# A change to a kernel

A Trainium2 kernel in raw Bass. Each change is traced through the code before it is run; then its result is given, and at the end why.

## The inputs

From the reference program:

~~~python
D_MODEL = 1024
BATCH = 1
SEQ = 256
DEPTH = 2
SSM_GROUP = 16
SSM_GROUPS = 32
SSM_WIDTH = SSM_GROUP * SSM_GROUPS
SSM_STATE = 64
N_HEADS = 8
HEAD_DIM = 64
V_DIM = 2 * HEAD_DIM
QK_WIDTH = N_HEADS * 2 * HEAD_DIM
ATTN_WIDTH = N_HEADS * V_DIM
Q_BLOCK = 128
ROPE_THETA = 10000.0
IN_COLS = SSM_WIDTH + 2 * QK_WIDTH + ATTN_WIDTH + 2 * D_MODEL
SPLITS = [SSM_WIDTH,
          SSM_WIDTH + QK_WIDTH,
          SSM_WIDTH + 2 * QK_WIDTH,
          SSM_WIDTH + 2 * QK_WIDTH + ATTN_WIDTH,
          SSM_WIDTH + 2 * QK_WIDTH + ATTN_WIDTH + D_MODEL]
D_FF = 2816
N_EXPERTS = 8
TOP_K = 2
N_DENSE = (DEPTH + 1) // 2
N_MOE = DEPTH // 2
EPS = 1e-6
SUBLN_EPS = 1e-5
kernel_name = 'hybrid_s5_diffattn_moe_trunk'
~~~

The reference program's inputs, by name, type and shape:

~~~text
x: float32 [1, 256, 1024]
positions: int32 [1, 256]
mix_norm: float32 [2, 1024]
w_in: float32 [2, 1024, 5632]
ssm_lambda_re: float32 [2, 32, 64]
ssm_lambda_im: float32 [2, 32, 64]
ssm_log_dt: float32 [2, 32]
ssm_b_re: float32 [2, 32, 64, 16]
ssm_b_im: float32 [2, 32, 64, 16]
ssm_c_re: float32 [2, 32, 16, 64]
ssm_c_im: float32 [2, 32, 16, 64]
ssm_d: float32 [2, 32, 16]
w_glu: float32 [2, 512, 512]
b_glu: float32 [2, 512]
lambda_q1: float32 [2, 64]
lambda_k1: float32 [2, 64]
lambda_q2: float32 [2, 64]
lambda_k2: float32 [2, 64]
subln: float32 [2, 128]
w_proj_ssm: float32 [2, 512, 1024]
w_proj_attn: float32 [2, 1024, 1024]
w_out: float32 [2, 1024, 1024]
ffn_norm: float32 [2, 1024]
dense_w_gate: float32 [1, 1024, 2816]
dense_w_up: float32 [1, 1024, 2816]
dense_w_down: float32 [1, 2816, 1024]
router_w: float32 [1, 1024, 8]
moe_w_gate: float32 [1, 8, 1024, 2816]
moe_w_up: float32 [1, 8, 1024, 2816]
moe_w_down: float32 [1, 8, 2816, 1024]
final_norm: float32 [1024]
~~~

## The kernel

This version passes the check below. Parts that the changes do not touch are left out, as marked.

~~~python
import math
from contextlib import ExitStack
import numpy as np
import concourse.bass as bass
from concourse import mybir
F32 = mybir.dt.float32
F32R = mybir.dt.float32r
BF16 = mybir.dt.bfloat16
I32 = mybir.dt.int32
U32 = mybir.dt.uint32
ALU = mybir.AluOpType
ACT = mybir.ActivationFunctionType
AX_X = mybir.AxisListType.X
P = 128
SEQ, D, DEPTH = 256, 1024, 2
NT = SEQ // P
KD = D // P
GROUPS, GCH, STATE = 32, 16, 64
PAIRS = GROUPS * STATE // P
SSM_W = GROUPS * GCH
CT = SSM_W // P
LAGS = 4
BLK = SEQ // LAGS
QUADS = PAIRS // 4
HEADS, HD = 8, 64
SCALE = HD ** -0.5
FF, EXPERTS = 2816, 8
FB = 256
NJ = FF // FB
EPS, SUB_EPS = 1e-6, 1e-5
DOUBLINGS = [1 << n for n in range(6)]
PROLOGUE = 0
NEG = -1.0e30
MAX_ROUNDS = EXPERTS + 3
TWO_PI_HI, TWO_PI_MID = 6.28125, 0.0019350051879882812
TWO_PI_LO = 2 * math.pi - TWO_PI_HI - TWO_PI_MID
ROUND = 12582912.0
PI_IN = 3.1415925
SLOT = 2048
SEG = 33
NRAW, NW, AHEAD = 4, 3, 2
RAW_POS = [i % 4 if i < 24 else (i - 24) % 3 for i in range(SEG)]
RAW_USES = [RAW_POS.count(p) for p in range(NRAW)]
GROUP_BLOCK = 512
BLOCK_COUNT = 18
U_BLOCK, GLU, GA1, PS0, PA0, WO0 = 0, 10, 11, 12, 14, 16
PAIR_OF = [0, 1, 0, 1, 0, 1, 0, 0, 0, 3, 0, 3, 0, 3, 1, 0, 3, 1]
LATE_SLOTS = [(GLU, 0, 1), (GA1, 0, 2), (GA1, 1, 2), (PA0, 0, 2), (PS0, 0, 1), (PS0 + 1, 0, 1), (PA0, 1, 2),
              (PA0 + 1, 0, 2), (PA0 + 1, 1, 2), (WO0, 0, 2), (WO0 + 1, 0, 2), (WO0, 1, 2), (WO0 + 1, 1, 2)]
EVAC_BY_ACT = {0, 5, 6, 7, 8, 9, 10, 11}
ACCA_L = 2 * len(EVAC_BY_ACT)
ACCV_L = 2 * (BLOCK_COUNT - len(EVAC_BY_ACT))
def slot_block(i):
    if i < 20:
        return i // 2, i % 2, 2
    return LATE_SLOTS[i - 20]
BU_AT = {7: 0, 9: 1, 11: 2, 13: 3}
STATES_AT = {s + 1: b for s, b in BU_AT.items()}
# ... lines 59 to 66 stand in the diff
def lam_init(l):
    return 0.8 - 0.6 * math.exp(-0.3 * l)
FFN_SLOTS = [("g", 0), ("u", 0)]
for _j in range(NJ - 1):
    FFN_SLOTS += [("g", _j + 1), ("u", _j + 1), ("d", _j)]
FFN_SLOTS += [("d", NJ - 1)]
FFN_AT = {what: i for i, what in enumerate(FFN_SLOTS)}
NB = 6
ROUND_SLOTS = [(w, 0, h) for w in "gu" for h in range(2)]
ROUND_SLOTS += [("g", 1, 0), ("g", 1, 1), ("u", 1, 0), ("u", 1, 1)]
for _j in range(2, NB - 1):
    ROUND_SLOTS += [("g", _j, 0), ("d", 2 * _j - 4, 0), ("g", _j, 1), ("d", 2 * _j - 3, 0), ("u", _j, 0), ("u", _j, 1)]
ROUND_SLOTS += [("g", NB - 1, 0), ("u", NB - 1, 0)] + [("d", _m, 0) for _m in range(2 * NB - 6, NJ)]
ROUND_AT = {what: i for i, what in enumerate(ROUND_SLOTS)}
LAST_UP = [ROUND_AT["u", j, 1 if j < NB - 1 else 0] for j in range(NB)]
SCATTERS = [(0, 0, 6), (0, 1, 7), (1, 0, 0), (1, 1, 1)]
NR, RAHEAD = 5, 3
LOADED = NR + RAHEAD
ROUND_POS = [i % 5 if i < 25 else (i - 25) % 4 for i in range(SEG)]
ROUND_USES = [ROUND_POS.count(p) for p in range(NR)]
COLUMN_ARRAYS = [
    ("b_glu", DEPTH * CT, lambda a: by_chunk(a["b_glu"][:, SSM_ORDER], CT)),
    ("ssm_d", DEPTH * PAIRS, lambda a: lag_rows(a["ssm_d"])),
    ("lam_re", DEPTH * PAIRS, lambda a: by_chunk(a["ssm_lambda_re"], PAIRS)),
    ("lam_im", DEPTH * PAIRS, lambda a: by_chunk(a["ssm_lambda_im"], PAIRS)),
    ("log_dt", DEPTH * PAIRS, lambda a: np.repeat(a["ssm_log_dt"].reshape(DEPTH, PAIRS, 2).transpose(2, 0, 1), STATE, 0)),
    ("subln", DEPTH, lambda a: a["subln"].transpose(1, 0)),
    ("positions", NT, lambda a: np.ascontiguousarray(a["positions"].reshape(NT, P).transpose(1, 0)).view(np.float32)),
    ("inv_freq", HD // 2, lambda a: np.repeat(inv_freq(), P, 0)),
]
COL_AT = {n: sum(k for _, k, _ in COLUMN_ARRAYS[:i]) for i, (n, _, _) in enumerate(COLUMN_ARRAYS)}
COLUMNS = sum(k for _, k, _ in COLUMN_ARRAYS)
def before_in(pos, i):
    for back in range(i - 1, i - 1 - SEG, -1):
        if pos[back % SEG] == pos[i]:
            return back
def mixer_mid(l, s):
    todo = list(SETUP_MID.get(s, [])) if l == 0 else []
# ... lines 105 to 113 left out
def mixer_tail(l, s):
    todo = list(SETUP_TAIL.get(s, [])) if l == 0 else []
# ... lines 116 to 127 left out
for _l in range(DEPTH):
    TR += [(_l, "h1", g) for g in range(4)]
    for _s in range(SEG):
        for _w, _h in mixer_mid(_l, _s) + mixer_tail(_l, _s):
            if _w in ("wT", "o", "oT", "bT", "tT"):
# ... lines 133 to 144 left out
def trunk(nc, t):
    ctx = ExitStack()
    with ctx:
        here = [(nc.sbuf_base + 63) // 64 * 64]
        def at(name, shape, dt, addr):
            return nc.alloc_sbuf_tensor_at(name, list(shape), dt, offset=addr)
# ... lines 151 to 208 left out
        lamP = sb("lambda_powers", [P, 2, LAGS + 1, DEPTH * PAIRS])
        lamC = lamP[:, :, 1:LAGS + 1, :]
        gP = sb("zoh_powers", [P, 2, LAGS, DEPTH * PAIRS])
        w4 = sb("block_turn", [P, 2, DEPTH * PAIRS])
        m4 = sb("block_mag", [P, DEPTH * PAIRS])
        delta = sb("delta16", [P, GCH])
        U4 = sb("uT_lags", [P, PAIRS, BLK])
        a_q, a_k, a_v = room(8192), room(8192), room(8192)
        a_u, a_yh, a_yl = room(4096), room(4096), room(4096)
        a_tab = room(32768)
        a_rr = room(16384)
        a_att = room(6144)
        qT = at("qT", [P, HEADS, SEQ], F32, a_q)
        kT = at("kT", [P, HEADS, SEQ], F32, a_k)
        v = at("v_tok", [P, NT, D], F32, a_v)
        outsq = [at("square_out0", [P, D], F32, a_q), at("square_out1", [P, D], F32, a_u),
                 at("square_out2", [P, D], F32, a_hT)]
        grow = at("gain_row", [P, D], F32, a_q + 4096)
        xn = at("x_normed", [P, NT, D], F32, a_v)
        uS = at("uT_by_lag", [P, LAGS, CT, BLK], F32, a_u)
        zT = at("zT_by_lag", [P, LAGS, CT, BLK], F32, a_u)
        ySh = at("yS_hi", [P, CT, SEQ], F32R, a_yh)
        ySl = at("yS_lo", [P, CT, SEQ], F32R, a_yl)
        tab = at("s5_turns", [P, 2, PAIRS, BLK], F32, a_tab)
        Bt = at("s5_b_lags", [P, 2, PAIRS, STATE], F32, a_tab + 8192)
        Ere = at("s5_c_re", [P, PAIRS, LAGS + 1, GCH], F32, a_tab + 16384)
        Ein = at("s5_c_nim", [P, PAIRS, LAGS + 1, GCH], F32, a_tab + 21504)
        Tm = at("s5_direct", [P, PAIRS, LAGS, GCH], F32, a_tab + 26624)
        Dd = at("s5_d_diag", [P, PAIRS, GCH], F32, a_tab + 30720)
        gs = at("gate_ssm", [P, NT, D], F32, a_tab)
        ga = at("gate_attn", [P, NT, D], F32, a_tab + 8192)
        yBh = at("yB_hi", [P, KD, SEQ], F32R, a_tab + 16384)
        yBl = at("yB_lo", [P, KD, SEQ], F32R, a_tab + 24576)
        RI = at("s5_r", [P, 2, 4 * BLK], F32, a_rr)
        AB = at("s5_products", [P, 2, 2, 4 * BLK], F32, a_rr + 4096)
        SS = at("s5_states", [P, 2, 2, 4 * BLK], F32, a_rr + 8192)
        dec = at("s5_decay", [P, PAIRS, BLK], F32, a_rr + 12288)
# ... lines 246 to 252 stand in the diff
        glt = at("glu_tanh", [P, CT, SEQ], F32, a_rr)
        ropeA = at("rope_a", [P, 512], F32, a_att)
        ropeB = at("rope_b", [P, 512], F32, a_att + 2048)
        ropeC = at("rope_c", [P, 512], F32, a_att + 4096)
        prob = at("prob", [P, 2, 384], F32, a_att)
        wT = at("attn_wT", [P, 384], F32, a_att + 3072)
        osq = sb("o_square_out", [P, 256])
        osb = at("o_tok", [P, 256], F32, a_att + 4608)
        Braw = at("s5_b_raw", [P, 2, PAIRS, GCH], F32, a_att + 2048)
        act_t = at("act_ff", [P, 2 * SEQ], F32, a_q)
        sg = at("silu_g", [P, 2 * SEQ], F32, a_q + 2048)
        aTh = at("actT_hi", [P, 2, 2, SEQ], F32R, a_u)
        aTl = at("actT_lo", [P, 2, 2, SEQ], F32R, a_yh)
        hsh = at("hsT_hi", [P, KD, P], F32R, a_k)
        hsl = at("hsT_lo", [P, KD, P], F32R, a_k + 4096)
        moe_act = at("eact_tok", [P, 512], F32, a_q)
        moe_sg = at("esilu_g", [P, 512], F32, a_q + 2048)
        bTh = at("eactT_hi", [P, 2, 4, P], F32R, a_hT)
        bTl = at("eactT_lo", [P, 2, 4, P], F32R, a_hT + 4096)
        rawx = at("w_raw_more", [P, 1, SLOT], F32, a_tab + 8192)
        whx = [at("w_hi_more0", [P, 1, SLOT], F32R, a_rr), at("w_hi_more1", [P, 1, SLOT], F32R, a_tab + 16384)]
        wlx = [at("w_lo_more0", [P, 1, SLOT], F32R, a_rr + 8192), at("w_lo_more1", [P, 1, SLOT], F32R, a_tab + 24576)]
        ysh = at("y_slots_hi", [P, D], F32R, a_yh)
        ysl = at("y_slots_lo", [P, D], F32R, a_yl)
        S = at("select", [P, NT, P], F32, a_att)
        ST = at("selectT", [P, SEQ], F32R, a_att + 1024)
        gfin = at("final_gain", [P, D], F32, a_u)
        outt = at("out_tok", [P, NT, D], F32, a_k)
        mp = [a_tab]
        def rt(name, shape, dt=F32):
            a = mp[0]
            mp[0] += size(shape, dt)
            return at(name, shape, dt, a)
        rw = rt("router_w", [P, KD, EXPERTS])
        rwh = rt("router_w_hi", [P, KD, EXPERTS], F32R)
        rwl = rt("router_w_lo", [P, KD, EXPERTS], F32R)
        lgT = rt("logits_by_expert", [P, SEQ])
# ... lines 290 to 304 left out
        Mb = rt("chosen_bf16", [P, NT, 8], BF16)
        belowf = rt("below_f", [P, P])
        ones = rt("ones", [P, P])
        cnt = rt("expert_counts", [P, 8])
        over = rt("over", [P, 8])
        overc = rt("over_cum", [P, 8])
        ohr = rt("over_round", [P, 3, 8])
        prod = rt("over_prod", [P, 3, 1 + 2 * NT, 8])
        picked = rt("over_picked", [P, 3, 1 + 2 * NT])
        placeR = rt("round_place", [P, NT, 12])
        gateR = rt("round_gate", [P, NT, 12])
        eF = rt("round_expert_f", [P, 12])
        eI = rt("round_expert", [P, 12], I32)
        rF = rt("rounds_f", [P, 1])
        rI = rt("rounds", [P, 1], I32)
        iota128 = rt("iota128", [P, P])
        iotai = rt("iota_int", [P, P], I32)
        pcol = rt("place_now", [P, NT])
        gcol = rt("gate_now", [P, NT])
        sp_ = [a_k]
        def su(name, shape, dt=F32):
            a = sp_[0]
            sp_[0] += size(shape, dt)
            return at(name, shape, dt, a)
        posi = cols[:, COL_AT["positions"]:COL_AT["positions"] + NT].bitcast(I32)
        posf = su("positions_f", [P, NT])
        ang = su("angle", [P, NT * 32 + DEPTH * PAIRS])
        angk = su("angle_turns", [P, NT * 32 + DEPTH * PAIRS])
        angr = su("angle_rest", [P, NT * 32 + DEPTH * PAIRS])
        rows_ = su("rows", [P, 4 * DEPTH * HD])
        lamv = rows_[:, 0:4 * DEPTH * HD].rearrange("p (n l d) -> p n l d", n=4, l=DEPTH)
        invf = cols[:, COL_AT["inv_freq"]:COL_AT["inv_freq"] + HD // 2]
        lamp = su("lambda_prod", [P, 2, DEPTH, HD])
        lams = su("lambda_sum", [P, 2, DEPTH])
        lame = su("lambda_exp", [P, 2, DEPTH])
        dtt = su("ssm_dt", [P, DEPTH, PAIRS])
        q1 = su("ssm_q1", [P, DEPTH, PAIRS])
# ... lines 342 to 348 stand in the diff
        def bank(b):
            return PS[:, b, :]
        s_raw = [sem(f"raw_landed{p}") for p in range(NR)]
        s_hi, s_lo, s_used = sem("w_hi_ready"), sem("w_lo_ready"), sem("w_used")
        s_x0, s_cols, s_c, s_b = sem("x_landed"), sem("columns_landed"), sem("c_landed"), sem("b_landed")
        s_lam = sem("lambda_rows_landed")
        s_gf, s_rw, s_out = sem("final_gain_landed"), sem("router_landed"), sem("out_stored")
        s_pool, s_dve, s_actc = sem("pool_step"), sem("dve_step"), sem("act_step")
        s_const = sem("constants_ready")
        s_q1, s_lams, s_lame = sem("decay_angle_ready"), sem("lambda_sums_ready"), sem("lambda_exp_ready")
        s_ang, s_trig, s_dt = sem("angles_ready"), sem("trig_ready"), sem("dt_ready")
        s_bl, s_e, s_tmz, s_tm = sem("b_powers_ready"), sem("c_powers_ready"), sem("direct_zeroed"), sem("direct_landed")
        s_u4, s_zt = sem("u_lags_landed"), sem("z_landed")
        s_ss, s_rstd, s_xn = sem("norm_sum"), sem("norm_rstd_ready"), sem("x_normed_ready")
        s_gr, s_xf, s_ft = sem("gain_row_landed"), sem("x_summed"), sem("dense_down_written")
        s_tr, s_thi = sem("tr_written"), sem("tr_hi_taken")
        s_trf = [sem("tr_free_even"), sem("tr_free_odd")]
        s_acc, s_accA, s_accV = sem("acc_written"), sem("acc_taken_act"), sem("acc_taken_dve")
        s_rope = sem("roped")
        s_bu, s_buf, s_rot = sem("bu_written"), sem("bu_taken"), sem("turned_back")
        s_yc, s_yv = sem("y_products"), sem("y_taken")
        s_gsq, s_gin, s_gth, s_yg, s_ygh, s_ygl = (sem("gelu_square"), sem("gelu_inner"), sem("gelu_tanh_ready"),
                                                   sem("gelu_ready"), sem("yS_hi_ready"), sem("yS_lo_ready"))
        s_sc, s_nb, s_ex, s_w = sem("scores_written"), sem("exp_bias_ready"), sem("exp_ready"), sem("attn_w_ready")
        s_osq, s_ors, s_on = sem("o_squared"), sem("o_rstd_ready"), sem("o_normed")
        s_m = sem("m_ready")
        s_alo = sem("actT_lo_ready")
        s_gu, s_sg, s_act = sem("gate_up_written"), sem("silu_ready"), sem("act_ready")
        s_lg, s_route = sem("exp_second_ready"), sem("routed")
        s_M = sem("choices_ready")
        s_rwh, s_rwl = sem("router_w_hi_ready"), sem("router_w_lo_ready")
        s_S, s_ysh, s_ysl, s_scat, s_scatv = sem("select_ready"), sem("y_hi_ready"), sem("y_lo_ready"), sem("scattered"), sem("scatter_taken")
        s_fin = sem("out_ready")
        s_one, s_grow = sem("one_row_ready"), sem("first_gain_spread")
        s_w4, s_turn = sem("block_turn_ready"), sem("turns_ready")
        R_TR = len(ROUND_TR)
        TR0 = len(TR)
# ... lines 386 to 416 left out
        def by_block(a):
            return a[:, :, :].rearrange("p c (k j) -> p (c k) j", j=LAGS)
# ... lines 419 to 462 left out
        def dve_split(dve, seg, i, r=None, ahead=False):
            dve.wait_ge(s_hi, nslot(seg, i + (SEG + 1 if ahead else 1), r))
            h, l_ = split_of(seg, i)
            nc.vector.tensor_tensor(l_, raw_of(seg, i), h.bitcast(F32), ALU.subtract).then_inc(s_lo, 1)
        def split_ahead(split, eng, seg, i):
            if i + AHEAD < SEG:
                split(eng, seg, i + AHEAD)
            elif seg < 2:
                split(eng, seg + 1, i + AHEAD - SEG)
# ... lines 472 to 479 left out
            def do(self, ins):
                ins.then_inc(self.s, 1)
                self.n += 1
            def settle(self):
                if self.r is None:
                    self.eng.wait_ge(self.s, self.n)
                else:
                    self.eng.wait_ge(self.s, self.r * self.per + self.n)
        block = ctx.enter_context(nc.Block())
        @block.sync
        def _(sp):
# ... lines 491 to 504 left out
            def load_s5(l):
                sp.dma_start(Braw[:, :, :, :], t["s5_b"][l]).then_inc(s_b, 16)
                sp.dma_start(Craw[:, :, :, :], t["s5_c"][l]).then_inc(s_c, 16)
            def rows(g, q):
                return slice(64 * g + GCH * q, 64 * g + GCH * (q + 1))
            def quad(a, g, d, q):
                return a[rows(g, d), :, :].rearrange("c (t q) k -> c t q k", q=4)[:, :, q, :]
            def u_to_lags(l):
                sp.wait_ge(s_accA, ACCA_L * l + 2)
                for q in range(4):
                    for d in range(LAGS):
                        for g in range(2):
                            sp.dma_start(quad(U4, g, d, q), uS[rows(g, q), LAGS - 1 - d, :, :]).then_inc(s_u4, 16)
            def z_from_lags(l):
                sp.wait_ge(s_yv, QUADS * (l + 1))
                for q in range(4):
                    for j in range(LAGS):
                        for g in range(2):
                            sp.dma_start(zT[rows(g, q), j, :, :], quad(U4, g, j, q)).then_inc(s_zt, 16)
            def shift_direct(l):
                sp.wait_ge(s_tmz, l + 1)
                sp.wait_ge(*freed(TR_AT[l, "tT", 0]))
                for d in range(LAGS):
                    for e in range(d + 1):
                        for g in range(2):
                            sp.dma_start(Tm[rows(g, d), :, LAGS - 1 - d + e, :], TS[rows(g, e), :, :]).then_inc(s_tm, 16)
# ... lines 531 to 572 left out
        def start_turns(own, l, V=nc.vector):
# ... lines 574 to 581 left out
        def double_turns(own, n, V=nc.vector, scratch=None):
# ... lines 583 to 593 left out
            own.do(V.tensor_tensor(T[:, 0], T[:, 0], u, ALU.subtract))
# ... lines 595 to 652 left out
        def _(act):
# ... lines 654 to 682 left out
            def setup_taken(l, w, h):
# ... lines 684 to 686 left out
                if w == "bT":
                    i = nc.scalar.activation(Bt[:, h // 2, 8 * (h % 2):8 * (h % 2) + 8, :].rearrange("p q n -> p (q n)"), b, ACT.Copy)
                else:
                    i = nc.scalar.activation(TS[:, :, :].rearrange("p q n -> p (q n)"), b[:, 0:PAIRS * GCH], ACT.Copy)
                i.then_inc(s_trf[n % 2], 1)
            act_split(act, 0, 0)
            for l in range(DEPTH):
# ... lines 694 to 701 left out
                for s in range(SEG):
                    if s == 2:
                        if l:
                            act.wait_ge(s_zt, 16 * 32)
                        for q in range(2):
                            act.wait_ge(s_acc, 2 * B0 + q + 1)
                            nc.scalar.activation(uS[:, :, 2 * q:2 * q + 2, :].rearrange("p i c k -> p i (c k)"),
                                                 bank(q).rearrange("p (n i) -> p i n", i=LAGS), ACT.Copy).then_inc(s_accA, 1)
# ... lines 710 to 750 left out
                    if s < SEG - 1:
                        split_ahead(act_split, act, seg, s)
                    if l == 0:
                        for w, h in SETUP_TAIL.get(s - 1, []) + SETUP_MID.get(s, []):
# ... lines 755 to 800 left out
                if l == 0:
                    split_ahead(act_split, act, seg, SEG - 1)
                    for j in range(NJ):
                        if j < NJ - 1:
                            split_ahead(act_split, act, 1, FFN_AT["g", j + 1] - AHEAD)
                            split_ahead(act_split, act, 1, FFN_AT["u", j + 1] - AHEAD)
# ... lines 807 to 812 left out
                        split_ahead(act_split, act, 1, FFN_AT["d", j] - AHEAD)
# ... lines 814 to 818 left out
                    split_ahead(act_split, act, 1, SEG - 2)
# ... lines 820 to 865 left out
        def _(dve):
# ... lines 867 to 910 left out
            def constants():
                dve.wait_ge(s_lame, 1)
                dve.wait_ge(s_trig, 3)
                own.do(V.tensor_tensor(nlam[:, :], lame[:, 1], lame[:, 0], ALU.subtract))
# ... lines 915 to 931 left out
                own.do(V.tensor_tensor(f(q4), f(lim), f(lim), ALU.mult))
                own.settle()
                own.do(V.tensor_scalar(f(q1), f(q1), -1.0, None, ALU.add))
                own.do(V.tensor_tensor(f(q3), f(q3), f(q4), ALU.add))
                own.settle()
                own.do(V.reciprocal(f(dtt), f(q3)))
                own.settle()
                own.do(V.tensor_tensor(f(s5fr), f(q1), f(lre), ALU.mult))
                own.do(V.tensor_tensor(f(q4), f(q2), f(lim), ALU.mult))
                own.do(V.tensor_tensor(f(s5fi), f(q2), f(lre), ALU.mult))
                own.do(V.tensor_tensor(f(q3), f(q1), f(lim), ALU.mult))
                own.settle()
                own.do(V.tensor_tensor(f(s5fr), f(s5fr), f(q4), ALU.add))
                own.do(V.tensor_tensor(f(s5fi), f(s5fi), f(q3), ALU.subtract))
                own.settle()
                own.do(V.tensor_tensor(f(s5fr), f(s5fr), f(dtt), ALU.mult))
                own.do(V.tensor_tensor(f(s5fi), f(s5fi), f(dtt), ALU.mult))
                def cmul(o, a, b, t1, t2, t3, t4):
                    own.settle()
                    own.do(V.tensor_tensor(t1, a[0], b[0], ALU.mult))
                    own.do(V.tensor_tensor(t2, a[1], b[1], ALU.mult))
                    own.do(V.tensor_tensor(t3, a[0], b[1], ALU.mult))
                    own.do(V.tensor_tensor(t4, a[1], b[0], ALU.mult))
                    own.settle()
                    own.do(V.tensor_tensor(o[0], t1, t2, ALU.subtract))
                    own.do(V.tensor_tensor(o[1], t3, t4, ALU.add))
                t1, t2, t3, t4 = (flat(a) for a in (q1, q2, q3, q4))
                lam = [(lr[:, d], li[:, d]) for d in range(LAGS + 1)]
                cmul(lam[2], lam[1], lam[1], t1, t2, t3, t4)
                cmul(lam[3], lam[2], lam[1], t1, t2, t3, t4)
                cmul(lam[4], lam[2], lam[2], t1, t2, t3, t4)
                w2 = (flat(dtt), angk[:, 0:DEPTH * PAIRS])
                c1 = (flat(s5c), flat(s5s))
                cmul(w2, c1, c1, t1, t2, t3, t4)
                cmul((w4[:, 0], w4[:, 1]), w2, w2, t1, t2, t3, t4)
                own.do(V.tensor_tensor(m4[:, :], flat(s5m), flat(s5m), ALU.mult))
                own.settle()
# ... lines 969 to 974 stand in the diff
                own.settle()
            def b_powers(l, part):
                if part == 0:
                    dve.wait_ge(s_b, 16 * (l + 1))
                ls = slice(l * PAIRS, (l + 1) * PAIRS)
                full = [P, PAIRS, LAGS, GCH]
                br, bi = (Braw[:, c].rearrange("p q (o n) -> p q o n", o=1).to_broadcast(full) for c in range(2))
                gr, gi = (gP[:, c, :, ls].rearrange("p d (q o) -> p q d o", o=1).to_broadcast(full) for c in range(2))
                x1, x2 = pw1[:, :, :, :], pw2[:, :, :, :]
                if part == 0:
                    own.do(V.tensor_tensor(x1, br, gr, ALU.mult))
                    own.do(V.tensor_tensor(x2, bi, gi, ALU.mult))
                    own.settle()
                    V.tensor_tensor(Bl[l][:, 0], x1, x2, ALU.subtract).then_inc(s_bl, 1)
                    dve.wait_ge(s_bl, 2 * l + 1)
                    return
                own.do(V.tensor_tensor(x1, br, gi, ALU.mult))
                own.do(V.tensor_tensor(x2, bi, gr, ALU.mult))
                own.settle()
                V.tensor_tensor(Bl[l][:, 1], x1, x2, ALU.add).then_inc(s_bl, 1)
                dve.wait_ge(s_bl, 2 * l + 2)
            def c_powers(l, part):
                ls = slice(l * PAIRS, (l + 1) * PAIRS)
                if part == 0:
                    dve.wait_ge(s_c, 16 * (l + 1))
                    if l == 0:
                        own.do(V.tensor_reduce(delta[:, :], ident[:, :].rearrange("p (r c) -> p c r", c=GCH), AX_X, ALU.add))
                    own.do(V.tensor_copy(Ere[:, :, 0, :], Craw[:, 0]))
                    own.do(V.tensor_scalar(Ein[:, :, 0, :], Craw[:, 1], -1.0, None, ALU.mult))
                    own.settle()
                    own.do(V.tensor_tensor(Dd[:, :, :], dlag[:, l, :].rearrange("p (q o) -> p q o", o=1).to_broadcast([P, PAIRS, GCH]),
                                           delta[:, :].rearrange("p (o n) -> p o n", o=1).to_broadcast([P, PAIRS, GCH]), ALU.mult))
                x1, x2 = pw1[:, :, :, :], pw2[:, :, :, :]
                cr, ci = (Craw[:, c].rearrange("p q (o n) -> p q o n", o=1).to_broadcast([P, PAIRS, LAGS, GCH]) for c in range(2))
                pr, pi = (lamC[:, c, :, ls].rearrange("p d (q o) -> p q d o", o=1).to_broadcast([P, PAIRS, LAGS, GCH])
                          for c in range(2))
                if part == 0:
                    own.do(V.tensor_tensor(x1, cr, pr, ALU.mult))
                    own.do(V.tensor_tensor(x2, ci, pi, ALU.mult))
                    own.settle()
                    own.do(V.tensor_tensor(Ere[:, :, 1:LAGS + 1, :], x1, x2, ALU.subtract))
                    own.settle()
                    return
# ... lines 1018 to 1026 stand in the diff
                i = V.scalar_tensor_tensor(dst, src, scale, hi.bitcast(F32), ALU.mult, ALU.subtract)
                if last:
                    i.then_inc(s_trf[n % 2], 1)
            def norm_lo(l, which, g):
                n = TR_AT[l, ("h1", "h2")[which], g]
                q, kh = g // 2, g % 2
                dve.wait_ge(s_thi, thi[0] + ((0, 2, 1, 3).index(g) if (l, which) == (0, 0) else g) + 1)
                at_ = (slice(None), slice(4 * kh, 4 * kh + 4), slice(q * P, (q + 1) * P))
                V.tensor_tensor(hTl[at_], bank(norm_bank(l, which, g)).rearrange("p (k n) -> p k n", n=P), hTh[at_].bitcast(F32),
                                ALU.subtract).then_inc(s_trf[n % 2], 1)
            def norm_tail(l, which):
                norm_lo(l, which, 0)
                norm(2 * l + which, 1, [0])
                norm_lo(l, which, 1)
                norm(2 * l + which, 1, [1])
                for g in (2, 3):
                    norm_lo(l, which, g)
                thi[0] += 4
            def rope(l, b, q):
                blk = BLOCK_COUNT * l + b
                dve.wait_ge(s_acc, 2 * blk + q + 1)
                if b > 1 and q == 0:
                    dve.wait_ge(s_tr, TR_AT[l, "qkT", 2 * (b - 1) + 1] + 1)
                src = bank(2 * PAIR_OF[b] + q).rearrange("p (g h f) -> p g h f", g=8, h=2)
                A = ropeA if q == 0 else ropeC
                Av = A[:, :].rearrange("p (g h f) -> p g h f", g=8, h=2)
                Bv = ropeB[:, :].rearrange("p (g h f) -> p g h f", g=8, h=2)
                cs, sn, ns = cosT[:, q, :], sinT[:, q, :], nsinT[:, q, :]
                bc3 = lambda a: a.rearrange("p (g f) -> p g f", g=1).to_broadcast([P, 8, 32])
                own.do(V.tensor_tensor(Av[:, :, 0, :], src[:, :, 0, :], bc3(cs), ALU.mult))
                own.do(V.tensor_tensor(Av[:, :, 1, :], src[:, :, 1, :], bc3(cs), ALU.mult))
                own.do(V.tensor_tensor(Bv[:, :, 0, :], src[:, :, 1, :], bc3(ns), ALU.mult))
                V.tensor_tensor(Bv[:, :, 1, :], src[:, :, 0, :], bc3(sn), ALU.mult).then_inc(s_accV, 1)
                accv[0] += 1
                dve.wait_ge(s_accV, accv[0])
                own.settle()
                V.tensor_tensor(A[:, :], A[:, :], ropeB[:, :], ALU.add).then_inc(s_rope, 1)
                rp[0] += 1
                dve.wait_ge(s_rope, rp[0])
            accv, rp = [0], [0]
            def states(l, b):
# ... lines 1068 to 1079 left out
                own.do(V.tensor_tensor(RI[:, 1], A[:, 1], B[:, 0], ALU.subtract))
# ... lines 1081 to 1092 left out
                own.do(V.tensor_tensor(SS[:, b % 2, 0], A[:, 0], B[:, 1], ALU.subtract))
# ... lines 1094 to 1114 left out
            dve_split(dve, 0, 0)
            for l in range(DEPTH):
# ... lines 1117 to 1121 left out
                dve_split(dve, seg, 1)
# ... lines 1123 to 1125 left out
                for s in range(SEG):
# ... lines 1127 to 1148 left out
                        i.then_inc(s_w, 1)
                    if kt is not None:
                        dve.wait_ge(s_gsq, QUADS * l + kt + 1)
                        V.scalar_tensor_tensor(gel[:, kt, :], gel[:, kt, :], 1 / 0.044715, yb, ALU.add, ALU.mult).then_inc(s_gin, 1)
                    if 0 <= s - 18 < HEADS:
                        h = s - 18
                        n = TR_AT[l, "oT", h]
                        thi[0] += 1
                        dve.wait_ge(s_thi, thi[0])
                        if h == 0:
                            dve.wait_ge(s_yc, QUADS * (l + 1))
                        lo_of(yBl[:, h, :], bank(4 + n % 2)[:, 0:256], yBh[:, h, :], subg[:, l:l + 1], n)
                    if 0 <= s - 16 < HEADS:
                        h = s - 16
                        n = TR_AT[l, "wT", h]
                        dve.wait_ge(s_tr, n + 1)
                        if h:
                            dve.wait_ge(s_tr, TR_AT[l, "o", h - 1] + 1)
                        V.tensor_copy(wT[:, :], bank(4 + n % 2)[:, 0:384]).then_inc(s_trf[n % 2], 1)
                    if kt is not None:
                        dve.wait_ge(s_gth, QUADS * l + kt + 1)
                        V.scalar_tensor_tensor(U4[:, 4 * kt:4 * kt + 4, :].rearrange("p q k -> p (q k)"), gth[:, kt, :], 1.0, yb,
                                               ALU.add, ALU.mult).then_inc(s_yv, 1)
                    if 0 <= s - 15 < HEADS:
                        h = s - 15
                        dve.wait_ge(s_sc, HEADS * l + h + 1)
                        own.do(V.tensor_reduce(mx[:, 0:2], PS[:, 2:4, 256:384], AX_X, ALU.max))
                        own.do(V.tensor_reduce(mx[:, 2:4], PS[:, 2:4, 0:256], AX_X, ALU.max))
                        own.settle()
                        V.tensor_scalar(nb[:, :], mx[:, :], -SCALE, None, ALU.mult).then_inc(s_nb, 1)
                    if 0 <= s - 17 < HEADS:
                        h = s - 17
                        dve.wait_ge(s_ors, HEADS * l + h + 1)
                        for q in range(NT):
                            i = V.tensor_scalar(osb[:, q * P:(q + 1) * P], osb[:, q * P:(q + 1) * P], ors[:, q:q + 1],
                                                None, ALU.mult)
                        i.then_inc(s_on, 1)
                    if s == Z_LANDED_AT:
# ... lines 1187 to 1202 stand in the diff
                        rope(l, (s - 2) // 2, 0)
                    if s in (5, 7, 9, 11):
                        rope(l, (s - 3) // 2, 1)
                    if s == 23:
                        dve.wait_ge(s_ygh, 2 * (l + 1))
                        V.scalar_tensor_tensor(by_block(ySl), by_lag(zT), 0.25, by_block(ySh).bitcast(F32), ALU.mult,
                                               ALU.subtract).then_inc(s_ygl, 1)
                    if s in (28, 30):
                        for g in (s - 28, s - 27):
                            n = TR_AT[l, "mT", g]
                            thi[0] += 1
                            dve.wait_ge(s_thi, thi[0])
                            lo_of(hTl[:, 2 * g:2 * g + 2, :].rearrange("p k n -> p (k n)"), bank(4 + n % 2),
                                  hTh[:, 2 * g:2 * g + 2, :].rearrange("p k n -> p (k n)"), 0.5, n)
                    if s in (25, 26, 27, 29):
                        out_block(l, {25: PS0, 26: PS0 + 1, 27: PA0, 29: PA0 + 1}[s])
                    if s in (27, 29):
                        cs = slice(0, 512) if s == 27 else slice(512, 1024)
                        dve.wait_ge(s_accV, accv[0])
                        for q in range(NT):
                            i = V.tensor_tensor(gs[:, q, cs], gs[:, q, cs], ga[:, q, cs], ALU.add)
# ... lines 1224 to 1229 stand in the diff
                for b, q in ((WO0, 0), (WO0 + 1, 0), (WO0, 1)):
                    out_block(l, b, [q])
                norm(2 * l + 1, 0)
                out_block(l, WO0 + 1, [1])
                norm_tail(l, 1)
                if l == 0:
                    split_ahead(dve_split, dve, seg, SEG - 1)
                    for j in range(NJ):
                        if j < NJ - 1:
                            split_ahead(dve_split, dve, 1, FFN_AT["g", j + 1] - AHEAD)
                            split_ahead(dve_split, dve, 1, FFN_AT["u", j + 1] - AHEAD)
                        dve.wait_ge(s_sg, j + 1)
                        dve.wait_ge(s_gu, j + 1)
                        if j:
                            dve.wait_ge(s_alo, j)
                        V.tensor_tensor(act_t[:, :], sg[:, :], bank(gate_bank(j) + 1), ALU.mult).then_inc(s_act, 1)
                        split_ahead(dve_split, dve, 1, FFN_AT["d", j] - AHEAD)
                        if j in (1, 2):
                            b_powers(1, j - 1)
                        if j in (3, 4):
                            c_powers(1, j - 3)
                        if j == 4:
                            start_turns(own, 1)
                            own.settle()
                        if 4 <= j < 10:
                            turns(DOUBLINGS[j - 4:j - 3])
                        thi[0] += 1
                        dve.wait_ge(s_thi, thi[0])
                        V.tensor_tensor(aTl[:, j % 2].rearrange("p k n -> p (k n)"), act_t[:, :],
                                        aTh[:, j % 2].rearrange("p k n -> p (k n)").bitcast(F32),
                                        ALU.subtract).then_inc(s_alo, 1)
                    split_ahead(dve_split, dve, 1, SEG - 2)
                    def dense_sum(q, c):
                        dve.wait_ge(s_ft, 2 * q + c + 1)
                        i = V.tensor_tensor(x[:, q, c * 512:(c + 1) * 512], x[:, q, c * 512:(c + 1) * 512],
                                            bank(2 * q + c), ALU.add)
                        if c:
# ... lines 1267 to 1273 left out
            V.tensor_tensor(rwl[:, :, :], rw[:, :, :], rwh[:, :, :].bitcast(F32), ALU.subtract).then_inc(s_rwl, 1)
            dve_split(dve, 3, 0, PROLOGUE)
# ... lines 1276 to 1297 left out
            V.tensor_tensor(ex2[:, :], top[:, :, 1], top[:, :, 0], ALU.subtract).then_inc(s_lg, 1)
# ... lines 1299 to 1361 left out
            def hs_lo(n, g):
                V.tensor_tensor(hsl[:, 4 * g:4 * g + 4, :].rearrange("p k n -> p (k n)"), bank(4 + n % 2),
                                hsh[:, 4 * g:4 * g + 4, :].rearrange("p k n -> p (k n)").bitcast(F32),
                                ALU.subtract).then_inc(s_trf[n % 2], 1)
# ... lines 1366 to 1370 left out
            for i in range(1, RAHEAD):
                dve_split(dve, 3, i, PROLOGUE)
# ... lines 1373 to 1387 left out
            with dve.Fori(0, rounds) as r:
# ... lines 1389 to 1395 left out
                def act_lo(j):
                    t, n = hi_taken(f"act{j}"), block_width(j)
                    V.tensor_tensor(bTl[:, j % 2, 0:n // P].rearrange("p k n -> p (k n)"), bank(4 + t % 2)[:, 0:n],
                                    bTh[:, j % 2, 0:n // P].rearrange("p k n -> p (k n)").bitcast(F32),
                                    ALU.subtract).then_inc(s_trf[t % 2], 1)
                for i in range(SEG):
# ... lines 1402 to 1407 left out
                    round_split(dve_split, dve, i, r)
# ... lines 1409 to 1430 left out
                for c in range(2):
                    dve.wait_ge(s_ysh, r * 2 + (c + 1))
                    V.tensor_tensor(ysl[:, c * 512:(c + 1) * 512], bank(c), ysh[:, c * 512:(c + 1) * 512].bitcast(F32),
                                    ALU.subtract).then_inc(s_ysl, 1)
# ... lines 1435 to 1443 left out
        def _(pe):
# ... lines 1445 to 1472 left out
            def setup(l, w, h):
                b = tr_bank(TR_AT[l, w, h])
                pe.wait_ge(s_bl, 2 * l + (h // 2 + 1 if w == "bT" else 2))
                if w == "tT":
                    pe.wait_ge(s_e, l + 1)
                halves = [slice(64 * g, 64 * g + 64) for g in range(2)]
                if w == "bT":
                    for k in range(8):
                        for r in halves:
                            i = mm(b[r, k * STATE:(k + 1) * STATE],
                                   Bl[l][r, h // 2, 8 * (h % 2) + k, :, :].rearrange("p d n -> p (d n)"), ident[r, r],
                                   start=(k == 0), stop=(k == 7))
                else:
                    for p in range(PAIRS):
                        for c, E in enumerate((Ere, Ein)):
                            for r in halves:
                                mm(b[r, p * GCH:(p + 1) * GCH], Bl[l][r, c, p, :, :].rearrange("p d n -> p (d n)"), E[r, p, 0, :],
                                   start=(p == 0 and c == 0), stop=False)
                    for r in halves:
                        i = mm(b[r, 0:PAIRS * GCH], ident[r, r], Dd[r, :, :].rearrange("p q n -> p (q n)"), start=False, stop=True)
                i.then_inc(s_tr, 1)
            def between(l, todo):
                for what, h in todo:
# ... lines 1496 to 1535 left out
                    elif what in ("bT", "tT"):
                        setup(l, what, h)
                    elif what == "bu":
                        if h == 0:
                            pe.wait_ge(s_u4, 16 * 32 * (l + 1))
                            pe.wait_ge(*freed(TR_AT[l, "bT", 2]))
                            pe.wait_ge(*freed(TR_AT[l, "bT", 3]))
# ... lines 1543 to 1552 left out
                    elif what == "y":
# ... lines 1554 to 1559 left out
                        for k in range(4):
                            p = 4 * h + k
                            S = SS[:, h % 2, :, k * BLK:(k + 1) * BLK]
                            for g in range(2):
# ... lines 1564 to 1566 left out
                                mm(o[:, 1:BLK], Ere[r, p, 1:LAGS + 1, :].rearrange("p d n -> p (d n)"), S[r, 0, 0:BLK - 1], start=False, stop=False)
                                i = mm(o[:, 1:BLK], Ein[r, p, 1:LAGS + 1, :].rearrange("p d n -> p (d n)"), S[r, 1, 0:BLK - 1], start=False, stop=(k == 3))
# ... lines 1569 to 1810 left out
SSM_ORDER = np.arange(SSM_W).reshape(CT, 4, 2, GCH).transpose(0, 2, 1, 3).reshape(-1)
def lag_rows(d):
    rows = np.zeros((2, LAGS, GCH, DEPTH, PAIRS), d.dtype)
    rows[:, 0] = d.reshape(DEPTH, PAIRS, 2, GCH).transpose(2, 3, 0, 1)
# ... lines 1815 to 1849 left out
INPUTS = {
# ... lines 1851 to 1854 left out
    "s5_b": lambda a: np.stack([a[n].reshape(DEPTH, PAIRS, 2, STATE, GCH).transpose(0, 2, 3, 1, 4)
                                .reshape(DEPTH, P, PAIRS, GCH) for n in ("ssm_b_re", "ssm_b_im")], 2),
    "s5_c": lambda a: np.stack([a[n].reshape(DEPTH, PAIRS, 2, GCH, STATE).transpose(0, 2, 4, 1, 3)
                                .reshape(DEPTH, P, PAIRS, GCH) for n in ("ssm_c_re", "ssm_c_im")], 2),
# ... lines 1859 to 1877 left out
~~~

## The check

Each version is built for the chip and then run in the instruction-level simulator with its race detector on. The run must end, and the outputs must be finite and agree with the reference within bounds. A version can fail by a data race, a semaphore race, a deadlock, NaN or inf, wrong values, a read of memory that it has not written, or a refusal by the build. The simulator fills memory that was never written with NaN and refuses most reads of bytes that still belong to an earlier tile.

## Change 1, to the kernel above

~~~diff
--- before.py
+++ after.py
@@ -59,8 +59,8 @@
 Y_AT = {s + 2: b for s, b in BU_AT.items()}
 GELU_AT = {s + 3: b for s, b in BU_AT.items()}
 Z_LANDED_AT = 19
-SETUP_MID = {5: [("bT", 2), ("bT", 3)]}
-SETUP_TAIL = {4: [("bT", 0), ("bT", 1)], 5: [("tT", 0)]}
+SETUP_MID = {6: [("bT", 2), ("bT", 3)]}
+SETUP_TAIL = {5: [("bT", 0), ("bT", 1)], 7: [("tT", 0)]}
 FFN_SETUP = {4: ([("bT", 0), ("bT", 1)], [("bT", 2), ("bT", 3)]), 6: ([("tT", 0)], [])}
 def block_column(b):
     return (b - PS0 if b < PA0 else b - PA0 if b < WO0 else b - WO0) * 512
@@ -246,7 +246,7 @@
         pw1 = at("setup_tmp1", [P, PAIRS, LAGS, GCH], F32, a_rr)
         pw2 = at("setup_tmp2", [P, PAIRS, LAGS, GCH], F32, a_rr + 4096)
         TS = at("s5_direct_lags", [P, PAIRS, GCH], F32, a_rr + 8192)
-        Bl = [at(f"s5_b_powers{l}", [P, 2, PAIRS, LAGS, GCH], F32, (a_q, a_k)[l]) for l in range(DEPTH)]
+        Bl = [at(f"s5_b_powers{l}", [P, 2, PAIRS, LAGS, GCH], F32, (a_v, a_k)[l]) for l in range(DEPTH)]
         ABp = at("first_turn_products", [P, 2, 2, BLK * 4], F32, a_yh)
         gel = at("gelu_tmp", [P, QUADS, 4 * BLK], F32, a_yl)
         gth = at("gelu_tanh", [P, QUADS, 4 * BLK], F32, a_yh)
@@ -342,7 +342,7 @@
         q2 = su("ssm_q2", [P, DEPTH, PAIRS])
         q3 = su("ssm_q3", [P, DEPTH, PAIRS])
         q4 = su("ssm_q4", [P, DEPTH, PAIRS])
-        Craw = at("s5_c_raw", [P, 2, PAIRS, GCH], F32, a_att)
+        Craw = at("s5_c_raw", [P, 2, PAIRS, GCH], F32, a_yl)
         assert here[0] <= nc.sbuf_usable_end, (here[0], nc.sbuf_usable_end)
         assert mp[0] <= a_tab + 8192 and sp_[0] <= a_k + 8192
         PS = ctx.enter_context(nc.psum_tensor("psum", [P, 8, 512], F32))
@@ -969,6 +969,7 @@
                 V.tensor_tensor(m4[:, :], m4[:, :], m4[:, :], ALU.mult).then_inc(s_w4, 1)
                 fr, fi = (flat(a).rearrange("p (o n) -> p o n", o=1).to_broadcast([P, LAGS, DEPTH * PAIRS])
                           for a in (s5fr, s5fi))
+                split_ahead(dve_split, dve, 0, 1)
                 tmp = [a[:, 8 * d:8 * d + 8].rearrange("p q d n -> p (q d n)")[:, 0:LAGS * DEPTH * PAIRS]
                        .rearrange("p (d n) -> p d n", d=LAGS) for d in range(2) for a in (pw1, pw2)]
                 cmul((gP[:, 0], gP[:, 1]), (lr[:, 0:LAGS], li[:, 0:LAGS]), (fr, fi), *tmp)
@@ -1018,9 +1019,9 @@
                 own.do(V.tensor_tensor(x1, cr, pi, ALU.mult))
                 own.do(V.tensor_tensor(x2, ci, pr, ALU.mult))
                 own.settle()
-                own.do(V.tensor_tensor(x1, x1, x2, ALU.add))
-                own.settle()
-                V.tensor_scalar(Ein[:, :, 1:LAGS + 1, :], x1, -1.0, None, ALU.mult).then_inc(s_e, 1)
+                x1, x2 = (a.rearrange("p q d n -> p q (d n)") for a in (x1, x2))
+                V.scalar_tensor_tensor(Ein[:, :, 1:LAGS + 1, :].rearrange("p q d n -> p q (d n)"), x1, -1.0, x2,
+                                       ALU.mult, ALU.subtract).then_inc(s_e, 1)
                 dve.wait_ge(s_e, l + 1)
             thi = [0]
             def lo_of(dst, src, hi, scale, n, last=True):
@@ -1187,16 +1188,12 @@
                         dve.wait_ge(s_ygh, 2 * l + 1)
                         V.scalar_tensor_tensor(by_block(ySl), by_lag(zT), 0.5, by_block(ySh).bitcast(F32),
                                                ALU.mult, ALU.subtract).then_inc(s_ygl, 1)
-                    if l == 0 and s < 5:
+                    if l == 0 and s in (0, 2, 3, 4):
                         split_ahead(dve_split, dve, seg, s)
                     if l == 0 and s == 0:
                         constants()
-                    if l == 0 and s == 1:
-                        b_powers(0, 0)
-                    if l == 0 and s == 2:
-                        b_powers(0, 1)
                     if l == 0 and s in (2, 3):
-                        c_powers(0, s - 2)
+                        b_powers(0, s - 2)
                     if s in STATES_AT:
                         states(l, STATES_AT[s])
                     if s in (4, 6, 8, 10):
@@ -1224,6 +1221,9 @@
                         i.then_inc(s_m, 1)
                     if s < SEG - 1 and (l or s >= 5):
                         split_ahead(dve_split, dve, seg, s)
+                    if l == 0 and s == 5:
+                        c_powers(0, 0)
+                        c_powers(0, 1)
                     if s == 21:
                         dve.wait_ge(s_accA, ACCA_L * l + 2 * sum(1 for k in range(GLU + 1) if k in EVAC_BY_ACT))
                         V.scalar_tensor_tensor(by_lag(zT), by_block(glt), 1.0, by_lag(zT), ALU.add, ALU.mult).then_inc(s_yg, 1)
~~~

### Trace

1. Diff inventory.
   - `SETUP_MID`/`SETUP_TAIL`: bT0 and bT1 go from tail 4 to tail 5, bT2 and bT3 from mid 5 to mid 6, tT from tail 5 to tail 7.
   - `Bl[0]`: `a_q` to `a_v`.
   - `Craw`: `a_att` to `a_yl`.
   - `constants`: gains `split_ahead(dve_split, dve, 0, 1)`.
   - `c_powers` part 1: three steps become one `scalar_tensor_tensor`.
   - DVE slots: split at s in (0, 2, 3, 4); `b_powers` at 2 and 3; `c_powers` at 5.

2. Who computes the operands of the moved PE work? `setup` waits `s_bl` at 1 for bT0/bT1, at 2 for bT2/bT3 and tT, and `s_e` at 1 for tT. DVE raises `s_bl` to 1 at s=2 and to 2 at s=3, and `s_e` to 1 at s=5. DVE before s=5 needs block 1 (`rope(0,1,0)` at s=4, q=1 at s=5), the product of slots 2 and 3. Tail 5 comes later on PE, so nothing there feeds back.

3. `Bl[0]` has 2*16*4*16*4 = 8192 bytes and `a_v` is `room(8192)`, so it fits. Does it overwrite `xn`, which also starts at `a_v`? The readers of `xn` are the h1 transposes. `norm_lo` waits `s_thi` after each transpose has been taken. If the left-out prologue uses the same norm path, DVE has observed all four before s=2. Does `v` overwrite `Bl[0]` too early? Evacuations of v belong to blocks 5 and 6, slots 10 to 13, and wait for `s_acc`. PE issues those matmuls after tail 7, and the Trainium skill's TensorE page states that matmuls start and complete in program order. So the last `Bl[0]` read, in tT, finishes first. This closes on both sides. `qT` in `a_q` no longer meets `Bl[0]`.

4. `Braw` is at `a_att+2048`, 2048 bytes, equal to `ropeB`. `b_powers(0,1)` ends with `dve.wait_ge(s_bl, 2)` at s=3; the first `ropeB` write is at s=4. Closed. `Craw` at the old address would meet `ropeA` at s=4, before `c_powers(0,0)` at s=5; at `a_yl` it does not.

5. Who else uses `a_yl` (4096 bytes; `Craw` takes 2048)? `gel` is written after y products, which need `states` at s=8 on DVE, after `c_powers` has waited `s_e`. `ySl` comes later still. Layer 0 closes. For layer 1, the DMA of `Craw` must come after the last PE read of `ySl`, in the PS0+1 block of slot 25. Its neighbour `Braw` overlaps `prob`, `wT` and `osb`; `prob` ends at 3072 and `Braw` spans 2048 to 4096. `wT` for head 7 is written at s=23 and read by the following o product. The `load_s5(1)` call lies in omitted lines, so its exact wait cannot be checked. The load is consumed in the FFN at j=1 to j=4, where `aTh` and `aTl` use `a_u` and `a_yh`, not `a_yl`.

6. The extra split. At s=0 DVE splits slot 2, then `constants` splits slot 3 by `i + AHEAD`. At s=1 no split remains; s=2 gives slot 4, s=3 slot 5, s=4 slot 6, and s=5 slot 7 by the unchanged line. The order 2,3,4,5,6,7 has no gap or repeat, so `s_lo` values stay in slot order. Can DVE stall inside `constants`? It waits for hi of slot 3, made by ACT at s=1, which reuses slot 0's buffer. PE finishes slot 0 with lo 0, split before the loop. The printed ACT lines show no wait at s=0 or 1 on the rest of `constants`. The following `cmul` settles on `own`, including the `m4` square issued before.

7. New arithmetic: `(x1 * -1.0) - x2` equals `-(x1 + x2)`. `own.settle()` stands before it, so both products have landed. `Ein[:, :, 1:LAGS+1, :]` has d step 16 and n count 16, so `(d n)` merges to a 64-element run with q step 80. The x views merge likewise. All are FP32 in SBUF, starting in partition 0. `s_e` is raised once and waited on by DVE, closing the next use of `pw1`.

8. Scratch at `a_rr`: `pw1` and `pw2` cover 0 to 8191, `TS` 8192 to 9215. `states(0,0)` at s=8 writes `RI`, `AB` and `SS[:,0,0]`, which covers 8192 to 9215, exactly `TS`. Can DVE overwrite `TS` before `shift_direct` reads it? tT is now taken by ACT at s=8 (`SETUP_TAIL.get(s - 1, [])`), closer than before. Only `s_tm` reports those DMA reads, and the Trainium skill's DMA page makes the full count the evidence of completion. The wait is not printed. A wait in `states` at s=8 is likely satisfiable, since the `s_bl` and `s_e` that tT waits for are raised on DVE by s=5, before it. The printed part of bu at slot 7 waits `s_u4` and bT2/bT3, not `s_tm`. No conflict follows from printed code.

9. Bu at slot 7: bT2 and bT3 are issued in mid 6, and the two `freed` waits cover both parities, hence bT0 and bT1 as well. ACT at s=6 takes tail 5 and mid 6 together in order bT0, bT1, bT2, bT3, the old pattern one slot later. Could a qkT between them invert ACT's order? `TR_AT` is rebuilt from the same lists, but the ACT position of qkT is omitted. This remains a possible cycle, not a shown one.

10. SP order: ACT at s=8 splits slot 10 before taking tT, so raw 10 must be issued before `shift_direct(0)` blocks SP. Formerly this was raw 8. Raw 10 needs lo 6, done at DVE s=4. The call position is omitted; the y consumer is slot 9 and prefetch reaches four buffers, so a call after raw 10 is compatible.

11. Weighing. No printed line gives a certain failure. The riskiest new access is `Bl[0]` over `xn` and under `v`, closed by the `s_thi` waits and by `s_acc` with PE order. The remaining risk is a cycle from the later tT against the omitted SP or ACT order, then the layer 1 `Craw` load. The forecast is that it passes.

Verdict before the run: it passes the check (chance of passing: 66 in 100).

### Result

The version passed the check. It also gave the right result on a Trainium2 chip.

## Why change 1 passed

A near version read memory that it had not written, or went out of bounds:

~~~text
RuntimeError: Attempt to read data for sbuf tensor s5_c_raw_202 (id: 159) accessed memory that's potentially conflicting with
  - rope_a_123 (line 150, 
~~~

From that version to this one:

~~~diff
--- before.py
+++ after.py
@@ -247,5 +247,5 @@
         pw2 = at("setup_tmp2", [P, PAIRS, LAGS, GCH], F32, a_rr + 4096)
         TS = at("s5_direct_lags", [P, PAIRS, GCH], F32, a_rr + 8192)
-        Bl = [at(f"s5_b_powers{l}", [P, 2, PAIRS, LAGS, GCH], F32, (a_q, a_k)[l]) for l in range(DEPTH)]
+        Bl = [at(f"s5_b_powers{l}", [P, 2, PAIRS, LAGS, GCH], F32, (a_v, a_k)[l]) for l in range(DEPTH)]
         ABp = at("first_turn_products", [P, 2, 2, BLK * 4], F32, a_yh)
         gel = at("gelu_tmp", [P, QUADS, 4 * BLK], F32, a_yl)
@@ -343,5 +343,5 @@
         q3 = su("ssm_q3", [P, DEPTH, PAIRS])
         q4 = su("ssm_q4", [P, DEPTH, PAIRS])
-        Craw = at("s5_c_raw", [P, 2, PAIRS, GCH], F32, a_att)
+        Craw = at("s5_c_raw", [P, 2, PAIRS, GCH], F32, a_yl)
         assert here[0] <= nc.sbuf_usable_end, (here[0], nc.sbuf_usable_end)
         assert mp[0] <= a_tab + 8192 and sp_[0] <= a_k + 8192
~~~

The easiest break was `Craw`. Change 1 moves `c_powers(0, 0)` to s=5, while `rope(0, 1, 0)` runs at s=4 and writes `ropeA` at `a_att`, 512*4 = 2048 bytes. `Craw` is 2*16*16*4 = 2048 bytes, so at `a_att` it would be wholly overwritten first. The line that keeps it right is `Craw = at("s5_c_raw", [P, 2, PAIRS, GCH], F32, a_yl)`. In layer 0 the other users of `a_yl` come later: `gel` first needs the y products, after `states` at s=8, and `c_powers` ends at s=5 with `dve.wait_ge(s_e, l + 1)`.

The near version kept `a_att`. It also kept `Bl[0]` at `a_q`, which `qT` shares; the message does not name that pair. Its message names a read of `s5_c_raw` conflicting with `rope_a`. That matches the `c_powers` read after the rope write; the exact instruction is likely, since the message is cut short. The rule, that the simulator refuses most reads of bytes now held by another tensor, comes from the message and the check. In the kernel before the change, `c_powers` ran at s=2 and 3, ahead of the rope, and that order protected `a_att`.

`Braw` may stay at `a_att + 2048`: `b_powers(0, 1)` finishes at s=3 with its wait on `s_bl`, before `ropeB` is written at s=4.

The trace in hindsight. The forecast was right. Step 4 decided it: it found the `ropeA` overlap that the near version's message names, although step 11 ranked `Bl[0]` as the riskiest access.

Step 5 is false in "`Braw` overlaps `prob`, `wT` and `osb`". `Braw` spans offsets 2048 to 4095 of `a_att`, while `osb` starts at 4608, so of these three only `prob` and `wT` overlap it.

Step 6 is wrong in "including the `m4` square issued before" if it means the first settle in `cmul`. The square issued just before the new split increments `s_w4`, not the counter of `own`, so the first settle in `cmul` does not wait for it; the earlier square was already settled. This does no harm here, since that `cmul` neither reads nor writes `m4`.

Step 3 rested partly on the left-out norm prologue. Steps 5, 8, 9 and 10 left open the layer 1 load, the wait guarding `TS`, ACT's order around the qkT work, and the `shift_direct` call. The pass shows no failure from these in the simulator, and the chip run gave the right result; neither shows the unseen lines.

To carry over. When a read is moved later in a kernel with hand-placed overlapping buffers, compare its new slot with the first write of every tensor sharing its bytes; here `Craw` at s=5 against `ropeA` at s=4.
